# A change to a kernel

A Trainium2 kernel in raw Bass. Each change is traced through the code before it is run; then its result is given, and at the end why.

## The inputs

From the reference program:

~~~python
D_MODEL = 1024
BATCH = 1
SEQ = 512
DEPTH = 1
DEC_BATCH = 8
DEC_SEQ = 1
PAST_LEN = 1024
PAGE_SIZE = 128
MIX_WIDTH = D_MODEL
CONV_CH = MIX_WIDTH // 2
CONV_K = 31
HEAD_DIM = 64
N_HEADS = (MIX_WIDTH - CONV_CH) // HEAD_DIM
N_KV = 2
GQA_R = N_HEADS // N_KV
ROT_DIM = HEAD_DIM // 4
ROPE_THETA = 500000.0
CMP_LEN = 32
CMP_STRIDE = 16
CMP_HIDDEN = 2 * HEAD_DIM
SEL_BLOCK = 64
N_SEL = 16
WINDOW = 512
Q_BLOCK = 64
D_FF = 4 * D_MODEL
N_IN = 2 * CONV_CH + N_HEADS * HEAD_DIM + 6 * N_KV * HEAD_DIM + 3 * N_HEADS
EPS = 1e-6
NEG = -1e30
kernel_name = 'hymba_conformer_nsa_decode_step'
~~~

The reference program's inputs, by name, type and shape:

~~~text
x_prompt: float32 [1, 512, 1024]
x_sample: float32 [8, 1, 1024]
cache_k_cmp: float32 [1, 80, 128, 2, 64]
cache_v_cmp: float32 [1, 80, 128, 2, 64]
cache_k_sel: float32 [1, 80, 128, 2, 64]
cache_v_sel: float32 [1, 80, 128, 2, 64]
cache_k_win: float32 [1, 8, 512, 2, 64]
cache_v_win: float32 [1, 8, 512, 2, 64]
cache_conv: float32 [1, 8, 30, 512]
page_table: int32 [8, 8]
g_pre_mix: float32 [1, 1024]
w_in: float32 [1, 1024, 2328]
conv_w: float32 [1, 31, 512]
conv_b: float32 [1, 512]
conv_ln_g: float32 [1, 512]
conv_ln_b: float32 [1, 512]
cmp_k_w1: float32 [1, 32, 64, 128]
cmp_k_b1: float32 [1, 128]
cmp_k_w2: float32 [1, 128, 64]
cmp_k_pe: float32 [1, 32, 64]
cmp_v_w1: float32 [1, 32, 64, 128]
cmp_v_b1: float32 [1, 128]
cmp_v_w2: float32 [1, 128, 64]
cmp_v_pe: float32 [1, 32, 64]
w_out: float32 [1, 1024, 1024]
g_post_mix: float32 [1, 1024]
g_pre_ffn: float32 [1, 1024]
w_up: float32 [1, 1024, 4096]
w_down: float32 [1, 4096, 1024]
g_post_ffn: float32 [1, 1024]
~~~

## The kernel

This version passes the check below. Parts that the changes do not touch are left out, as marked.

~~~python
from contextlib import ExitStack
import numpy as np
import concourse.bass as bass
from concourse import mybir
F32 = mybir.dt.float32
F32R = mybir.dt.float32r
BF16 = mybir.dt.bfloat16
I32 = mybir.dt.int32
U32 = mybir.dt.uint32
ALU = mybir.AluOpType
ACT = mybir.ActivationFunctionType
AX = mybir.AxisListType
P = 128
D = 1024
KT = D // P
TP = 512
NS = 8
T = TP + NS
HT = T // 2
QT = TP // P
CH = 512
CT = CH // P
TAPS = 31
HD = 64
NH = 8
G = 2
R = NH // G
PAST = 1024
PAGE = 128
NPG = PAST // PAGE
WIN = 512
STRIDE = 16
NCH_S = PAST // STRIDE
NCH_P = TP // STRIDE
NBLK = PAST // 64
EPS = 1e-6
NEG = -1e30
B_CK, B_CV, B_IN, B_PK, B_PV, B_OUT, B_FFN = 0, 1, 2, 11, 12, 13, 17
N_BLOCKS = B_FFN + 32
N_Z = 18
BW = KT * 2 * P
V_GPRE, V_CB, V_LG, V_LB, V_GPOST, V_GPRE2, V_GPOST2 = 0, 8, 12, 16, 20, 28, 36
V_B1, V_CW, V_PE = 44, 46, 46 + CT * TAPS
N_VEC = V_PE + 32
C_ID, C_PERM, C_COS, C_SIN = 0, 128, 256, 256 + T
C_MASK = C_SIN + T
C_VIS = C_MASK + 128
C_VISB = C_VIS + 128
C_HM = C_VISB + 128
C_BM = C_HM + 24
C_RS = C_BM + 8
C_EB = C_RS + 64
C_OV = C_EB + 64
C_J = C_OV + 16
C_CI = C_J + 14
C_PAR = C_CI + 2
N_C = C_PAR + 2
ROPE = (1, 0, 1, 0, 1, 0, 1, 1, 1, 1)
TOKSLOT = {0: 0, 1: 1, 2: 2, 4: 3}
UNITS = [(r, g, br, i) for r in range(R) for g in range(G) for br in range(2) for i in range(QT)]
N_UNITS = len(UNITS)
NORM_AT = {5: (0, 1), 6: (2, 3, 4), 7: (5, 6, 7)}
LAG = 3
def SPLITS(b):
    return b + 1 if b < B_PK else b - 1
Y_DVE = [(k, slice(0, T)) for k in range(5)] + [(5, slice(0, HT))]
Y_POOL = [(6, slice(0, T)), (7, slice(0, T)), (5, slice(HT, T))]
DV_CMAX, DV_PN, DV_DROP, DV_SMAX, DV_WMAX, DV_PS, DV_P = 1, 11, 20, 22, 23, 29, 33
DP_PN, DP_IM1, DP_IM2, DP_PTS, DP_PT, DP_OT = 1, 2, 3, 4, 5, 6
PC_DONE = 10
TV_SUM, TV_XC = 3, 4
TV_NRM = TV_XC + CT + 1
def hymba_step(nc, A):
    ctx = ExitStack()
    with ctx:
        def psum(name):
            return ctx.enter_context(nc.psum_tensor(name, [P, 2, 512], F32))
        def sem(name):
            return ctx.enter_context(nc.semaphore(name))
        def region(*groups):
            out, most = {}, 0
            for group in groups:
                size = 0
                with ExitStack() as scope:
                    for name, shape, dt in group:
                        out[name] = scope.enter_context(nc.sbuf_tensor(name, shape, dt))
                        n = int(np.prod(shape[1:])) * (2 if dt == BF16 else 4)
                        size += -(-n // 32) * 32
                most = max(most, size)
            ctx.enter_context(nc.sbuf_tensor("space_of_" + groups[0][0][0], [P, most // 4], F32))
            return out
        def sb(name, shape, dt=F32):
            return ctx.enter_context(nc.sbuf_tensor(name, shape, dt))
        xT = sb("xT", [P, KT, T])
        wraw = [sb(f"wraw{i}", [P, BW]) for i in range(2)]
        wH = [sb(f"wH{i}", [P, BW], F32R) for i in range(2)]
        wL = [sb(f"wL{i}", [P, BW], F32R) for i in range(2)]
# ... lines 98 to 102 left out
        ident = sb("ident", [P, P])
# ... lines 104 to 117 left out
        actH = [(cH if k < CT else oH)[:, k % CT, :] for k in range(KT)]
        actL = [(cL if k < CT else oL)[:, k % CT, :] for k in range(KT)]
# ... lines 120 to 138 left out
        XW = 260
# ... lines 140 to 156 left out
        with ExitStack() as pre:
            for name, shape, dt in base:
                out[name] = pre.enter_context(nc.sbuf_tensor(name, shape, dt))
            with ExitStack() as scope:
                for name, shape, dt in cmp_:
                    out[name] = scope.enter_context(nc.sbuf_tensor(name, shape, dt))
            for name, shape, dt in mixer:
                out[name] = pre.enter_context(nc.sbuf_tensor(name, shape, dt))
            for group in (inproj, attn, tail):
                with ExitStack() as scope:
                    for name, shape, dt in group:
                        out[name] = scope.enter_context(nc.sbuf_tensor(name, shape, dt))
# ... lines 169 to 174 left out
        XH, XL = [out["XH0"], out["XH1"]], [out["XL0"], out["XL1"]]
# ... lines 176 to 179 left out
        KTb, Pb, PTb, Pc = [KTb0, KTb1], [Pb0, Pb1, Pb2, KTb0[:, 0:TP]], [PTb0, PTb1], KTb1[:, 0:1024]
        mixT = out["mixT"]
        sqb = [sq[0]] + [sq[1] if k % 2 else rb for k in range(1, KT)]
        hH, hL, fs, r2, rl0, rl1, h20, h21 = (out[n] for n, _, _ in ffn)
        rl, h2 = [rl0, rl1], [h20, h21]
        def C(c0, n, p0=0, p1=P):
            return cst[p0:p1, c0 - C_PERM:c0 - C_PERM + n]
        PA, PB, PR, PS = psum("PA"), psum("PB"), psum("PR"), psum("PS")
        PZ = [PA, PB]
        s_vec, s_cst, s_x, s_misc, s_wg, s_pt, s_us = (sem(n) for n in (
            "vec_loaded", "const_loaded", "x_loaded", "w2_loaded", "wg_loaded", "pt_loaded", "us_loaded"))
        s_raw = [sem(f"block_loaded{i}") for i in range(2)]
        s_whi, s_split, s_wgs = sem("block_hi"), sem("block_split"), sem("wg_split")
        s_init, s_initd, s_idx = sem("pool_init"), sem("dve_init"), sem("idx_ready")
        s_grp = sem("group_done")
        s_gmm = sem("gates_done")
        s_add, s_rh = sem("square_added"), sem("rinv_half")
        s_sq, s_st, s_std, s_rinv = sem("squared"), sem("mean_fed"), sem("std_ready"), sem("rinv_ready")
        s_nt, s_nh, s_nl = sem("norm_tmp"), sem("norm_hi"), sem("norm_lo")
        s_sig, s_u, s_z = sem("sigmoid_ready"), sem("glu_ready"), sem("z_ready")
# ... lines 200 to 205 left out
        s_rc = [sem(f"cmp_raw_loaded{i}") for i in range(4)]
        s_xt, s_xh, s_xl, s_pe, s_cmm = sem("x_turned"), sem("x_hi"), sem("x_lo"), sem("pe_col"), sem("cmp_unit")
# ... lines 208 to 220 left out
        s_S, s_mx, s_ex, s_pn, s_T, s_ev, s_pv, s_oh, s_ol = (sem(n) for n in (
            "att_scores", "att_max", "att_exp", "att_norm", "att_turned", "att_evac", "att_pv", "att_ohi", "att_olo"))
        s_sm = sem("att_small")
        s_tv, s_ta, s_tp = sem("tail_dve"), sem("tail_act"), sem("tail_pe")
        s_evt = sem("tile_evacuated")
# ... lines 226 to 229 left out
        s_h2, s_hh, s_hl = sem("h_squared"), sem("h_hi"), sem("h_lo")
        s_warm = sem("table_loaded")
        block = ctx.enter_context(nc.Block())
        NORMS = range(4)
# ... lines 234 to 248 left out
            def load(slot, b):
                sp.dma_start(wraw[slot][:, :], A_wblk[bass.ds(b, 1)].rearrange("o p n -> (o p) n"))\
                    .then_inc(s_raw[slot], 16)
# ... lines 252 to 274 left out
        def _(pool):
# ... lines 276 to 283 left out
            def split(b, s, raw_count, n_split, free_sem=None, free_count=0):
                pool.wait_ge(s_raw[s], raw_count)
                if free_sem is not None:
                    pool.wait_ge(free_sem, free_count)
                pool.tensor_tensor(wH[s][:, :], wraw[s][:, :], zero[:, :].broadcast_to([P, BW]), ALU.add)\
                    .then_inc(s_whi, 1)
                pool.wait_ge(s_whi, n_split)
                pool.tensor_tensor(wL[s][:, :], wraw[s][:, :], wH[s][:, :].bitcast(F32), ALU.subtract)\
                    .then_inc(s_split, 1)
            pools_c = [A["pool_kc"], A["pool_vc"]]
            def gather(u):
                kv, pr = divmod(u, 4)
                if u >= 4:
                    pool.wait_ge(s_xt, 4 * (u - 3))
                pool.indirect_dma_start(rawc[u % 4][:, :], None, pools_c[kv],
                                        bass.IndirectOffsetOnAxis(ap=idx[:, pr:pr + 1], axis=0))\
                    .then_inc(s_rc[u % 4], 16)
# ... lines 301 to 320 left out
            pool.wait_ge(s_wgs, 1)
            pool.tensor_tensor(wgL[:, :], wg[:, :], wgH[:, :].bitcast(F32), ALU.subtract).then_inc(s_wgs, 1)
            split(8, 0, 16 * 5, 9, s_grp, 10)
            split(9, 1, 16 * 5, 10, s_grp, 12)
# ... lines 325 to 327 left out
            def dec_load(i):
                kv, b = divmod(i, NS)
                pool.indirect_dma_start(rks[i % 2][:, :], None, pools_s[kv],
                                        bass.IndirectOffsetOnAxis(ap=idx[:, 4 + b:5 + b], axis=0))\
                    .then_inc(s_dec[i % 2], 16)
# ... lines 333 to 342 left out
            split(15, 1, 16 * 8, 14, s_grp, 20)
            split(16, 0, 16 * 9, 15, s_grp, 22)
            split(17, 1, 16 * 9, 16, s_grp, 24)
            for k in range(KT):
                pool.wait_ge(s_scaled, k + 1)
                pool.tensor_tensor(xT[:, k, :], xT[:, k, :], mixT[:, k, :], ALU.add).then_inc(s_res, 1)
            split(18, 0, 16 * 10, 17, s_grp, 26)
            with pool.Fori(0, (N_BLOCKS - 19) // 2) as i:
                for e in range(2):
                    split(19, 1 - e, 16 * (10 + i + e), 18 + 2 * i + e, s_grp, 28 + 4 * i + 2 * e)
            for k in range(1, 6):
                pool.wait_ge(s_fsq, k + 1)
                if k >= 2:
# ... lines 356 to 364 left out
        def _(act):
            def square(norm, k, src):
                if k >= 3:
                    act.wait_ge(s_add, 6 * norm + k - 2)
                act.activation(sqb[k][:, :].rearrange("p (a b) -> p a b", a=2) if norm == 1 else sqb[k][:, :],
                               src, ACT.Square).then_inc(s_sq, 1)
            def root(norm, mean):
                act.wait_ge(s_st, norm + 1)
                act.activation(rb[:, :].rearrange("p (a b) -> p a b", a=2), mean[:, :, 0:HT], ACT.Sqrt,
                               bias=epsc[:, :]).then_inc(s_std, 1)
            n_warm = [0]
            def load_table(f):
                act.wait_ge(s_init, 6)
                if n_warm[0]:
                    act.wait_ge(s_warm, n_warm[0])
                act.activation(warm[:, :], epsc[:, :], f).then_inc(s_warm, 1)
                n_warm[0] += 1
            def x_evac(u, i):
                act.wait_ge(s_xt, 4 * u + i + 1)
                act.activation(XH[u % 2][:, 2 * i:2 * i + 2, 0:256],
                               PR[:, i % 2, :].rearrange("p (j n) -> p j n", j=2), ACT.Copy).then_inc(s_xh, 1)
            def norm_hi(ks):
                for k in ks:
                    act.wait_ge(s_nt, k + 1)
                    act.activation(actH[k], sq[k % 2][:, :], ACT.Copy).then_inc(s_nh, 1)
            def gelu(u):
                kv = u // 4
                act.wait_ge(s_cmm, u + 1)
                act.wait_ge(s_bias, kv + 1)
                if u >= 2:
                    act.wait_ge(s_w2m, u - 1)
                act.activation(hc[u % 2][:, 0:256], PA[:, u % 2, 0:256], ACT.Gelu_apprx_tanh,
                               bias=biasc[:, kv:kv + 1]).then_inc(s_gelu, 1)
            act.dma_start(pt_i[:, :], A["pt_rep"]).then_inc(s_pt, 16)
            act.dma_start(C(C_CI, 2), A["consts"][:, C_CI:C_CI + 2]).then_inc(s_pt, 16)
            load_table(ACT.Gelu_apprx_tanh)
            act.wait_ge(s_raw[0], 16)
            act.activation(wH[0][:, :], wraw[0][:, :], ACT.Copy).then_inc(s_whi, 1)
            act.wait_ge(s_vec, 32)
            for u in range(8):
# ... lines 405 to 407 left out
                if pr == 0:
                    act.wait_ge(s_pei, 2)
                    act.activation(XH[u % 2][:, :, 256:258], vec[:, V_PE + 16 * kv:V_PE + 16 * kv + 16]
                                   .rearrange("p (a j) -> p j a", a=2), ACT.Copy).then_inc(s_pe, 1)
                for i in range(4):
                    x_evac(u, i)
                if 2 <= u < 5:
                    act.wait_ge(s_x, 16)
                    for k in range(3 * (u - 2), min(3 * (u - 1), KT)):
                        square(0, k, xT[:, k, :])
                if u == 4:
                    act.wait_ge(s_init, 6)
# ... lines 420 to 425 left out
            def tok_evac(c):
                act.wait_ge(s_tok, c + 1)
                dst = vtok[:, (c - 3) // 2] if c in (3, 5) else ktok[:, TOKSLOT[c]]
                act.activation(dst[:, 0:QT, :], PS[:, 0, :].rearrange("p (t d) -> p t d", t=QT), ACT.Copy)\
                    .then_inc(s_tokA, 1)
            def store_tok(c):
                act.wait_ge(s_tokA, c + 1)
                act.wait_ge(s_tokD, c + 1)
                src = vtok[:, (c - 3) // 2] if c in (3, 5) else ktok[:, TOKSLOT[c]]
                act.dma_start(A["p_rows"][c].rearrange("(t p) d -> p t d", p=P), src[:, 0:QT, :])\
                    .then_inc(s_kcd if c < 2 else s_tokst, 16)
                dst = A["s_rows"][c] if c < 4 else A["s_win"][c - 4][:, WIN - 1, :]
                act.dma_start(dst, src[0:NS, QT, :]).then_inc(s_tokst, 16)
            def kz_copies(bi, kfi):
                act.wait_ge(s_rope, kfi + 1)
                for g in range(G):
                    h = slice(g * HD, (g + 1) * HD)
                    act.activation(kz[h, bi, g, :], kf[kfi % 2][h, 0:TP], ACT.Copy).then_inc(s_kzc, 1)
                act.activation(knew[:, bi, :], kf[kfi % 2][:, TP:T], ACT.Copy).then_inc(s_kzc, 1)
            def prompt_chunks():
                act.wait_ge(s_rope, 1)
                act.wait_ge(s_z, 2)
                act.wait_ge(s_swp, 1)
                for kv, own in enumerate((kf[0], zr[1])):
                    for jj in range(2):
                        h = slice(jj * HD, (jj + 1) * HD)
                        for g, src in ((jj, own[h, 0:TP]), (1 - jj, PR[h, kv, :])):
                            act.activation(XP[h, kv, :, g * 32:(g + 1) * 32],
                                           src.rearrange("p (c t j) -> p t c j", t=8, j=2)[:, :, :, jj], ACT.Copy)\
                                .then_inc(s_xp, 1)
# ... lines 456 to 503 left out
            def window_load(i):
                kv, b = divmod(i, NS)
                if 2 <= i < NS + 2:
                    act.wait_ge(s_kt, 3 * (i - 1))
                elif i >= 2:
                    act.wait_ge(s_dpv, i - NS - 1)
                act.dma_start(rkw[i % 2][:, :], (A["win_k"], A["win_v"])[kv][b]).then_inc(s_win[i % 2], 16)
            def keys_evac(b):
                if b >= 2:
                    act.wait_ge(s_sc, b - 1)
                act.wait_ge(s_kt, 3 * b + 1)
                act.activation(KTb[b % 2][:, 0:512], PR[:, 0, :], ACT.Copy).then_inc(s_ktA, 1)
                act.wait_ge(s_kt, 3 * b + 3)
                act.activation(KTb[b % 2][:, 1024:1536], PS[:, 0, :], ACT.Copy).then_inc(s_ktA, 1)
                window_load(b + 2)
# ... lines 519 to 549 left out
            act.activation(PcT[:, :, :].rearrange("p c (i q) -> p i c q", i=QT),
                           PR[:, :, :].rearrange("p a (i c q) -> p (a i) c q", i=2, c=2), ACT.Copy).then_inc(s_cE, 1)
            window_load(NS + 7)
            for t in range(CT):
# ... lines 554 to 556 left out
                act.activation(sq[t % 2][:, :], yC[:, t, :], ACT.Silu, scale=vec[:, V_LG + t:V_LG + t + 1],
                               bias=vec[:, V_LB + t:V_LB + t + 1]).then_inc(s_ta, 1)
                act.wait_ge(s_ta, CT + 2 + 2 * t)
                act.activation(actH[t], sq[t % 2][:, :], ACT.Copy).then_inc(s_ta, 1)
            load_table(ACT.Exp)
            act.wait_ge(s_dpv, NS)
            act.activation(od[:, :].rearrange("p (a b) -> p a b", a=2), PA[0:8, :, :], ACT.Copy).then_inc(s_dA, 1)
            act.wait_ge(s_dP, DP_OT)
            for g in range(G):
                h = slice(g * HD, (g + 1) * HD)
                act.activation(oH[h, :, TP:T],
                               PS[h, 0, 0:64].rearrange("p (b g r) -> p g r b", b=NS, g=G)[:, g], ACT.Copy)\
                    .then_inc(s_dA, 1)
            for s in range(N_UNITS + LAG):
                if s < N_UNITS:
                    r, g, br, i = UNITS[s]
                    act.wait_ge(s_mx, s + 1)
                    if s >= 4:
                        act.wait_ge(s_T, s - 3)
                    act.activation(Pb[s % 4][:, 0:(i + 1) * P], PZ[s // 2 % 2][:, s % 2, 0:(i + 1) * P], ACT.Exp,
                                   bias=smx[:, s:s + 1], accum_out=sms[:, s:s + 1]).then_inc(s_ex, 1)
                if s >= LAG:
                    u = s - LAG
                    r, g, br, i = UNITS[u]
                    act.wait_ge(s_T, u + 1)
                    if u >= 2:
                        act.wait_ge(s_pv, u - 1)
                    act.activation(PTb[u % 2][:, 0:(i + 1) * P], PR[:, u % 2, 0:(i + 1) * P], ACT.Copy)\
                        .then_inc(s_ev, 1)
                if s >= 20 and s % 16 == 4 and s < N_UNITS:
                    rr = s // 16 - 1
                    act.wait_ge(s_pv, 16 * (rr + 1))
                    act.activation(actH[CT + rr][:, 0:TP], PS[:, rr % 2, :], ACT.Copy).then_inc(s_oh, 1)
            act.wait_ge(s_pv, N_UNITS)
            act.activation(actH[KT - 1][:, 0:TP], PS[:, 1, :], ACT.Copy).then_inc(s_oh, 1)
            load_table(ACT.Sqrt)
            for k in range(KT):
                act.wait_ge(s_grp, N_Z + k + 1)
                square(1, k, PZ[k % 2][:, :, 0:HT])
            root(1, PS)
            for k in range(KT):
                act.wait_ge(s_res, k + 1)
                act.activation(actH[k], xT[:, k, :], ACT.Copy, scale=vec[:, V_GPRE2 + k:V_GPRE2 + k + 1])\
                    .then_inc(s_nh, 1)
# ... lines 601 to 603 left out
            for fh in range(2):
                def hidden(j, c, h_dst):
                    f = 16 * fh + 4 * j + c
                    act.wait_ge(s_evt, 8 + 8 * fh + f + 1)
                    if not isinstance(j, int) or fh or f >= 2:
                        act.wait_ge(s_hl, f - 1)
                    act.activation(h2[c % 2][:, :], rl[c % 2][:, :], ACT.Square).then_inc(s_h2, 1)
                    act.wait_ge(s_h2, f + 1)
                    act.activation(h_dst, h2[c % 2][:, :], ACT.Copy).then_inc(s_hh, 1)
                if fh == 0:
                    for c in range(4):
                        hidden(0, c, hH[:, c, :])
                with act.Fori(1 - fh, 4) as j:
                    for c in range(4):
                        hidden(j, c, hH[:, bass.ds(4 * j + c, 1), :].rearrange("p o t -> p (o t)"))
            act.wait_ge(s_hl, 32)
            fsq = [rl0, h21, h20, h21, h20, h21, sq[0], sq[1]]
            for k in range(KT):
                act.wait_ge(s_evt, 8 + 48 - 8 + k + 1)
                if 3 <= k < 6:
                    act.wait_ge(s_acc, k - 2)
# ... lines 625 to 629 left out
        def _(dve):
            def chain(ins, sm, n):
                ins.then_inc(sm, 1)
                dve.wait_ge(sm, n)
            def add_square(norm, k):
                dve.wait_ge(s_sq, KT * norm + k + 1)
                if 6 * norm + k >= 2:
                    dve.wait_ge(s_add, 6 * norm + k - 1)
                dve.tensor_tensor(sq[0][:, :], sq[0][:, :], sqb[k][:, :], ALU.add).then_inc(s_add, 1)
            def rinv(norm):
                dve.wait_ge(s_std, norm + 1)
                dve.reciprocal(rb[:, :], rb[:, :]).then_inc(s_rinv, 1)
                dve.wait_ge(s_rinv, norm + 1)
            def norm_lo(k):
                dve.wait_ge(s_nh, k + 1)
                dve.tensor_tensor(actL[k], sq[k % 2][:, :], actH[k].bitcast(F32), ALU.subtract).then_inc(s_nl, 1)
            dve.wait_ge(s_vec, 32)
            for i, X in enumerate((XH[0], XH[1], XL[0], XL[1])):
                ins = dve.memset(X[:, :, 256:XW].bitcast(U32), 0)
                ins.then_inc(s_pei if i < 2 else s_pel, 1)
            dve.wait_ge(s_whi, 1)
            dve.tensor_tensor(wL[0][:, :], wraw[0][:, :], wH[0][:, :].bitcast(F32), ALU.subtract).then_inc(s_split, 1)
            def cmp_out_evac(u):
                kv, pr = divmod(u, 4)
                dve.wait_ge(s_w2m, u + 1)
                dst = vcS[:, pr, :] if kv else kcS[:, pr * P:(pr + 1) * P]
                dve.tensor_copy(dst, PS[:, u % 2, 0:P]).then_inc(s_w2e, 1)
            for u in range(8):
                kv, pr = divmod(u, 4)
                if pr == 0:
                    dve.wait_ge(s_pel, 2)
                    dve.wait_ge(s_pe, kv + 1)
                    dve.tensor_tensor(XL[u % 2][:, :, 256:258], vec[:, V_PE + 16 * kv:V_PE + 16 * kv + 16]
                                      .rearrange("p (a j) -> p j a", a=2), XH[u % 2][:, :, 256:258].bitcast(F32),
                                      ALU.subtract).then_inc(s_pec, 1)
                for i in range(4):
                    c = slice(2 * i, 2 * i + 2)
                    dve.wait_ge(s_xh, 4 * u + i + 1)
                    dve.tensor_tensor(XL[u % 2][:, c, 0:256], PR[:, i % 2, :].rearrange("p (j n) -> p j n", j=2),
                                      XH[u % 2][:, c, 0:256].bitcast(F32), ALU.subtract).then_inc(s_xl, 1)
                if 2 <= u < 5:
                    for k in range(max(3 * (u - 2), 1), min(3 * (u - 1), KT - 1)):
                        add_square(0, k)
                if u == 4:
                    dve.wait_ge(s_std, 1)
# ... lines 675 to 697 left out
            dve.wait_ge(s_cst, 32)
            dve.tensor_copy(identb[:, :], ident[:, :]).then_inc(s_initd, 1)
            dve.tensor_copy(maskb[:, :], C(C_MASK, P)).then_inc(s_initd, 1)
            dve.wait_ge(s_init2, 3)
# ... lines 702 to 724 left out
            def conv_some(n):
                for _ in range(n):
                    left = [t for t in range(CT) if taps_done[t] < TAPS]
                    if left:
                        conv(left[0], 1)
# ... lines 730 to 750 left out
            def tok_evac_s(c):
                dve.wait_ge(s_tok, c + 1)
                dst = vtok[0:NS, (c - 3) // 2] if c in (3, 5) else ktok[0:NS, TOKSLOT[c]]
                dve.tensor_copy(dst[:, QT, :], PS[0:NS, 1, 0:P]).then_inc(s_tokD, 1)
# ... lines 755 to 791 left out
            def keys_evac(b):
                if b >= 2:
                    dve.wait_ge(s_sc, b - 1)
                dve.wait_ge(s_kt, 3 * b + 2)
                dve.tensor_copy(KTb[b % 2][:, 512:1024], PR[:, 1, :]).then_inc(s_ktD, 1)
# ... lines 797 to 806 left out
            def v(ins):
                ins.then_inc(s_dV, 1)
                nv[0] += 1
                dve.wait_ge(s_dV, nv[0])
# ... lines 811 to 879 left out
            def tvi(ins, wait=True):
                ins.then_inc(s_tv, 1)
                tv[0] += 1
                if wait:
                    dve.wait_ge(s_tv, tv[0])
# ... lines 885 to 891 left out
            def cv(ins):
                ins.then_inc(s_cV, 1)
                nc_[0] += 1
                dve.wait_ge(s_cV, nc_[0])
# ... lines 896 to 934 left out
            for s in range(N_UNITS + 1):
# ... lines 936 to 951 left out
                if s >= 20 and s % 16 == 4 and s < N_UNITS:
                    rr = s // 16 - 1
                    dve.wait_ge(s_oh, rr + 1)
                    dve.tensor_tensor(actL[CT + rr][:, 0:TP], PS[:, rr % 2, :], actH[CT + rr][:, 0:TP].bitcast(F32),
                                      ALU.subtract).then_inc(s_ol, 1)
            dve.wait_ge(s_oh, R)
            dve.tensor_tensor(actL[KT - 1][:, 0:TP], PS[:, 1, :], actH[KT - 1][:, 0:TP].bitcast(F32), ALU.subtract)\
                .then_inc(s_ol, 1)
            for k in range(KT):
                dve.wait_ge(s_grp, N_Z + k + 1)
                dve.wait_ge(s_sq, KT + k + 1)
                if 1 <= k < KT - 1:
                    add_square(1, k)
                dve.tensor_scalar(mixT[:, k, :].rearrange("p (a b) -> p a b", a=2), PZ[k % 2][:, :, 0:HT],
                                  vec[:, V_GPOST + k:V_GPOST + k + 1], None, ALU.mult).then_inc(s_evt, 1)
            dve.wait_ge(s_evt, KT)
            rinv(1)
            for j in range(KT + 2):
# ... lines 970 to 975 left out
                                             in1=actH[k].bitcast(F32), op0=ALU.mult, op1=ALU.subtract)\
                        .then_inc(s_nl, 1)
            dve.wait_ge(s_out, 16 * 4)
            for k in range(1, KT - 1):
                add_square(2, k)
            dve.wait_ge(s_nl, 2 * KT)
            GB = 26
            for fh in range(2):
                with dve.Fori(0, 4) as j:
                    for c in range(4):
                        dve.wait_ge(s_grp, GB + 32 * fh + 4 * j + c + 1)
                        dve.tensor_scalar(rl[c % 2][:, :].rearrange("p (a b) -> p a b", a=2), PZ[c % 2][:, :, 0:HT],
                                          0.0, None, ALU.max).then_inc(s_evt, 1)
                        dve.wait_ge(s_hh, 16 * fh + 4 * j + c + 1)
                        dve.tensor_tensor(hL[:, bass.ds(4 * j + c, 1), :].rearrange("p o t -> p (o t)"),
                                          h2[c % 2][:, :],
                                          hH[:, bass.ds(4 * j + c, 1), :].rearrange("p o t -> p (o t)").bitcast(F32),
                                          ALU.subtract).then_inc(s_hl, 1)
                if fh == 0:
                    dve.wait_ge(s_std, 3)
                    dve.tensor_tensor(r2[:, :], rb[:, :], rb[:, :], ALU.mult).then_inc(s_r, 1)
# ... lines 997 to 999 left out
                with dve.Fori(0, 4) as mp:
                    dve.wait_ge(s_evt, 24 * fh + 24)
                    for c in range(2):
                        dve.wait_ge(s_grp, GB + 32 * fh + 16 + 4 * mp + 2 + c + 1)
                        f3 = fs[:, bass.ds(2 * mp + c, 1), :].rearrange("p o (a b) -> p (o a) b", a=2)
                        if fh == 0:
                            dve.tensor_copy(f3, PZ[c % 2][:, :, 0:HT]).then_inc(s_evt, 1)
                        else:
                            dve.tensor_tensor(f3, f3, PZ[c % 2][:, :, 0:HT], ALU.add).then_inc(s_r, 1)
                            dve.wait_ge(s_r, 2 * mp + c + 2)
                            dve.tensor_tensor(f3, f3, r2[:, :].rearrange("p (a b) -> p a b", a=2), ALU.mult)\
                                .then_inc(s_evt, 1)
            dve.wait_ge(s_evt, 8 + 48)
            rinv(3)
            dve.wait_ge(s_fg, KT)
# ... lines 1015 to 1023 left out
        def _(pe):
            def feed_mean(norm, dst):
                for i, (sm, n, src) in enumerate(((s_add, 6 * norm + 6, sq[0]), (s_sq, KT * (norm + 1), sq[1]))):
                    pe.wait_ge(sm, n)
                    for hf in range(2):
                        mm = pe.matmul(dst[:, hf, 0:HT], ones[:, 0, :], src[:, hf * HT:(hf + 1) * HT],
                                       start=(i == 0), stop=(i == 1))
                mm.then_inc(s_st, 1)
            def group(s, c, pz, src_h, src_l, k0=0, first=True, last=True, nk=KT):
                for hf in range(2):
                    cols = slice(hf * HT, (hf + 1) * HT)
                    for k in range(nk):
                        w = slice(k * 2 * P + c * P, k * 2 * P + (c + 1) * P)
                        for i, (W_, X_) in enumerate(((wH, src_h), (wH, src_l), (wL, src_h))):
                            mm = pe.matmul(pz[:, hf, 0:HT], W_[s][:, w], X_[k0 + k][:, cols],
                                           start=(first and k == 0 and i == 0),
                                           stop=(last and k == nk - 1 and i == 2))
                mm.then_inc(s_grp, 1)
            def first_group(s, pz):
                for k in range(KT):
                    pe.wait_ge(s_nl, KT + k + 1)
                    for i, (W_, X_) in enumerate(((wH, actH), (wH, actL), (wL, actH))):
                        for hf in range(2):
                            mm = pe.matmul(pz[:, hf, 0:HT], W_[s][:, k * 2 * P:k * 2 * P + P],
                                           X_[k][:, hf * HT:(hf + 1) * HT],
                                           start=(k == 0 and i == 0), stop=(k == KT - 1 and i == 2))
                mm.then_inc(s_grp, 1)
            def turn_unit(u):
                pe.wait_ge(s_rc[u % 4], 16 * (u // 4 + 1))
                raw = rawc[u % 4][:, :].rearrange("p (g n) -> p g n", g=G)
                for i in range(4):
                    f = 4 * u + i
                    if f >= 2:
                        pe.wait_ge(s_xl, f - 1)
                    for jj in range(2):
                        for g in range(G):
                            jp = 2 * i + jj
                            mm = pe.transpose(PR[:, f % 2, (jj * 2 + g) * P:(jj * 2 + g + 1) * P],
                                              raw[:, g, jp * P:(jp + 1) * P], ident[:, :])
                    mm.then_inc(s_xt, 1)
            def cmp_mm(u, between=None):
                kv, pr = divmod(u, 4)
                N = 258 if pr == 0 else 256
                s = B_CK + kv
                pe.wait_ge(s_split, s + 1)
                pe.wait_ge(s_xl, 4 * u + 4)
                if pr == 0:
                    pe.wait_ge(s_pec, kv + 1)
                if u >= 2:
                    pe.wait_ge(s_gelu, u - 1)
                for t in range(16):
                    if t == 8 and between is not None:
                        between()
                    w = slice(t * P, (t + 1) * P)
                    sh = t // 8
                    for i, (W_, X_) in enumerate(((wH, XH), (wH, XL), (wL, XH))):
                        mm = pe.matmul(PA[:, u % 2, 0:N], W_[s][:, w], X_[u % 2][:, t % 8, sh:sh + N],
                                       start=(t == 0 and i == 0), stop=(t == 15 and i == 2))
                mm.then_inc(s_cmm, 1)
# ... lines 1083 to 1095 left out
                                       start=True, stop=True)
                mm.then_inc(s_w2m, 1)
            pe.wait_ge(s_vec, 32)
            for u in range(9):
                if u < 8:
                    turn_unit(u)
                def feed():
                    pe.wait_ge(s_init, 6)
                    feed_mean(0, PB)
# ... lines 1105 to 1108 left out
            def rot(z, j):
                pe.wait_ge(s_z, z + 1)
                if j == 0:
                    pe.wait_ge(s_cst, 32)
                else:
                    pe.wait_ge(s_rot2, j)
                if j == 1:
                    pe.wait_ge(s_xp, 8)
                for hf in range(2):
                    mm = pe.matmul(PR[:, hf, 0:HT], C(C_PERM, P), zr[z % 3][:, hf * HT:(hf + 1) * HT],
                                   start=True, stop=True)
                mm.then_inc(s_rot, 1)
# ... lines 1121 to 1213 left out
            def key_scores(b):
                pe.wait_ge(s_ktA, 2 * b + 2)
                pe.wait_ge(s_ktD, b + 1)
                q = Qpad[:, b * 64:(b + 1) * 64]
                f, l = b == 0, b == NS - 1
                pe.matmul(PA[0:64, 0, :], q, KTb[b % 2][:, 0:512], start=f, stop=l)
                pe.matmul(PA[0:64, 1, :], q, KTb[b % 2][:, 512:1024], start=f, stop=l)
                pe.matmul(PB[0:64, 0, :], q, KTb[b % 2][:, 1024:1536], start=f, stop=l).then_inc(s_sc, 1)
# ... lines 1222 to 1312 left out
            for s in range(N_UNITS + LAG + 1):
# ... lines 1314 to 1322 left out
                if LAG <= s < N_UNITS + LAG:
# ... lines 1324 to 1328 left out
                    for j in range(i + 1):
                        mm = pe.transpose(PR[:, u % 2, j * P:(j + 1) * P], Pb[u % 4][:, j * P:(j + 1) * P], ident[:, :])
                    mm.then_inc(s_T, 1)
                if s > LAG:
                    u = s - LAG - 1
# ... lines 1334 to 1346 left out
            pe.wait_ge(s_ol, R)
            pe.wait_ge(s_ex, N_UNITS)
            for k in range(KT):
                b = B_OUT + k // 2
                pe.wait_ge(s_split, SPLITS(b))
                if k >= 2:
                    pe.wait_ge(s_evt, k - 1)
                group(b % 2, k % 2, PZ[k % 2], actH, actL)
            feed_mean(1, PS)
            pe.wait_ge(s_evt, KT)
            hHk, hLk = ([h_[:, k, :] for k in range(16)] for h_ in (hH, hL))
            for fh in range(2):
                for q in range(2):
                    pe.wait_ge(s_split, SPLITS(B_FFN) - 1 + 16 * fh + q + 1)
                    for c in range(2):
                        pe.wait_ge(s_evt, 24 * fh + 2 * q + c + 7)
                        if fh == 0 and q == 0 and c == 0:
                            first_group(B_FFN % 2, PZ[0])
                        else:
                            group((B_FFN + q) % 2, c, PZ[c], actH, actL)
                    if fh == 0 and q == 0:
                        feed_mean(2, PS)
                with pe.Fori(1, 4) as j:
                    for q in range(2):
                        pe.wait_ge(s_split, SPLITS(B_FFN) - 1 + 16 * fh + 2 * j + q + 1)
                        for c in range(2):
                            pe.wait_ge(s_evt, 24 * fh + 4 * j + 2 * q + c + 7)
                            group((B_FFN + q) % 2, c, PZ[c], actH, actL)
                with pe.Fori(0, 4) as mp:
                    for q in range(2):
                        s = (B_FFN + q) % 2
                        pe.wait_ge(s_split, SPLITS(B_FFN) - 1 + 16 * fh + 8 + 2 * mp + q + 1)
                        pe.wait_ge(s_hl, 16 * fh + 8 * q + 8)
                        for c in range(2):
                            if q == 0:
                                pe.wait_ge(s_evt, 24 * fh + 16 + 2 * mp + c + 7)
                            group(s, c, PZ[c], hHk, hLk, q * KT, q == 0, q == 1)
            pe.wait_ge(s_std, 3)
# ... lines 1385 to 1390 left out
def kernel(**inputs):
# ... lines 1392 to 1395 left out
    def tiles(w):
        return w.reshape(-1, P, w.shape[-1]).transpose(1, 0, 2)
    def fm(v):
        return v.reshape(-1, P).T
    def chunks(n):
        return x[n].reshape(-1, STRIDE, G, HD).transpose(0, 2, 1, 3).reshape(-1, STRIDE * P)
# ... lines 1402 to 1416 left out
    for fh in range(2):
# ... lines 1418 to 1450 left out
    def rows(m):
        return np.concatenate([m, np.zeros((P - m.shape[0], m.shape[1]))], 0).astype(f32)
    same = (r64[:, None] // 4 == r64[None, :] // 4)
    consts = np.concatenate(
        [np.eye(P), perm, cos, sin, mask, vis, np.where(vis, 0, NEG),
         rows(r64[:, None] % 8 == np.arange(24)[None, :] % 8), rows(r64[:, None] // 8 == np.arange(8)[None, :]),
         rows(same), rows(np.arange(8)[:, None] == r64[None, :] // 8), rows(ov),
         rows(np.tile(np.arange(1, 15), (64, 1))), np.stack([p % 8, p % 16, p // 8 % 2 == 0, p // 8 % 2 == 1], 1)], 1).astype(f32)
# ... lines 1459 to 1479 left out
    for name, v in ins.items():
        v = np.ascontiguousarray(v)
        arrays[name + "_dram"] = v
        A[name] = nc.dram_tensor(name + "_dram", v.shape, mybir.dt.from_np(v.dtype), kind="ExternalInput").ap()
    for name, shape in outs.items():
        A[name] = nc.dram_tensor(name + "_dram", shape, F32, kind="ExternalOutput").ap()
# ... lines 1486 to 1500 left out
~~~

## The check

Each version is built for the chip and then run in the instruction-level simulator with its race detector on. The run must end, and the outputs must be finite and agree with the reference within bounds. A version can fail by a data race, a semaphore race, a deadlock, NaN or inf, wrong values, a read of memory that it has not written, or a refusal by the build. The simulator fills memory that was never written with NaN and refuses most reads of bytes that still belong to an earlier tile.

## Change 1, to the kernel above

~~~diff
--- before.py
+++ after.py
@@ -193,6 +193,7 @@
         s_init, s_initd, s_idx = sem("pool_init"), sem("dve_init"), sem("idx_ready")
         s_grp = sem("group_done")
         s_gmm = sem("gates_done")
+        s_ahi = sem("block_hi_by_scalar")
         s_add, s_rh = sem("square_added"), sem("rinv_half")
         s_sq, s_st, s_std, s_rinv = sem("squared"), sem("mean_fed"), sem("std_ready"), sem("rinv_ready")
         s_nt, s_nh, s_nl = sem("norm_tmp"), sem("norm_hi"), sem("norm_lo")
@@ -346,10 +347,11 @@
             for k in range(KT):
                 pool.wait_ge(s_scaled, k + 1)
                 pool.tensor_tensor(xT[:, k, :], xT[:, k, :], mixT[:, k, :], ALU.add).then_inc(s_res, 1)
-            split(18, 0, 16 * 10, 17, s_grp, 26)
+            pool.wait_ge(s_ahi, 1)
+            pool.tensor_tensor(wL[0][:, :], wraw[0][:, :], wH[0][:, :].bitcast(F32), ALU.subtract).then_inc(s_split, 1)
             with pool.Fori(0, (N_BLOCKS - 19) // 2) as i:
                 for e in range(2):
-                    split(19, 1 - e, 16 * (10 + i + e), 18 + 2 * i + e, s_grp, 28 + 4 * i + 2 * e)
+                    split(19, 1 - e, 16 * (10 + i + e), 17 + 2 * i + e, s_grp, 28 + 4 * i + 2 * e)
             for k in range(1, 6):
                 pool.wait_ge(s_fsq, k + 1)
                 if k >= 2:
@@ -411,9 +413,9 @@
                                    .rearrange("p (a j) -> p j a", a=2), ACT.Copy).then_inc(s_pe, 1)
                 for i in range(4):
                     x_evac(u, i)
-                if 2 <= u < 5:
+                if 2 <= u < 4:
                     act.wait_ge(s_x, 16)
-                    for k in range(3 * (u - 2), min(3 * (u - 1), KT)):
+                    for k in range(4 * (u - 2), 4 * (u - 1)):
                         square(0, k, xT[:, k, :])
                 if u == 4:
                     act.wait_ge(s_init, 6)
@@ -568,13 +570,6 @@
                                PS[h, 0, 0:64].rearrange("p (b g r) -> p g r b", b=NS, g=G)[:, g], ACT.Copy)\
                     .then_inc(s_dA, 1)
             for s in range(N_UNITS + LAG):
-                if s < N_UNITS:
-                    r, g, br, i = UNITS[s]
-                    act.wait_ge(s_mx, s + 1)
-                    if s >= 4:
-                        act.wait_ge(s_T, s - 3)
-                    act.activation(Pb[s % 4][:, 0:(i + 1) * P], PZ[s // 2 % 2][:, s % 2, 0:(i + 1) * P], ACT.Exp,
-                                   bias=smx[:, s:s + 1], accum_out=sms[:, s:s + 1]).then_inc(s_ex, 1)
                 if s >= LAG:
                     u = s - LAG
                     r, g, br, i = UNITS[u]
@@ -583,6 +578,13 @@
                         act.wait_ge(s_pv, u - 1)
                     act.activation(PTb[u % 2][:, 0:(i + 1) * P], PR[:, u % 2, 0:(i + 1) * P], ACT.Copy)\
                         .then_inc(s_ev, 1)
+                if s < N_UNITS:
+                    r, g, br, i = UNITS[s]
+                    act.wait_ge(s_mx, s + 1)
+                    if s >= 4:
+                        act.wait_ge(s_T, s - 3)
+                    act.activation(Pb[s % 4][:, 0:(i + 1) * P], PZ[s // 2 % 2][:, s % 2, 0:(i + 1) * P], ACT.Exp,
+                                   bias=smx[:, s:s + 1], accum_out=sms[:, s:s + 1]).then_inc(s_ex, 1)
                 if s >= 20 and s % 16 == 4 and s < N_UNITS:
                     rr = s // 16 - 1
                     act.wait_ge(s_pv, 16 * (rr + 1))
@@ -594,6 +596,8 @@
                 act.wait_ge(s_grp, N_Z + k + 1)
                 square(1, k, PZ[k % 2][:, :, 0:HT])
             root(1, PS)
+            act.wait_ge(s_raw[0], 16 * 10)
+            act.activation(wH[0][:, :], wraw[0][:, :], ACT.Copy).then_inc(s_ahi, 1)
             for k in range(KT):
                 act.wait_ge(s_res, k + 1)
                 act.activation(actH[k], xT[:, k, :], ACT.Copy, scale=vec[:, V_GPRE2 + k:V_GPRE2 + k + 1])\
@@ -667,8 +671,8 @@
                     dve.wait_ge(s_xh, 4 * u + i + 1)
                     dve.tensor_tensor(XL[u % 2][:, c, 0:256], PR[:, i % 2, :].rearrange("p (j n) -> p j n", j=2),
                                       XH[u % 2][:, c, 0:256].bitcast(F32), ALU.subtract).then_inc(s_xl, 1)
-                if 2 <= u < 5:
-                    for k in range(max(3 * (u - 2), 1), min(3 * (u - 1), KT - 1)):
+                if 2 <= u < 4:
+                    for k in range(max(4 * (u - 2), 1), min(4 * (u - 1), KT - 1)):
                         add_square(0, k)
                 if u == 4:
                     dve.wait_ge(s_std, 1)
@@ -976,21 +980,30 @@
                                              in1=actH[k].bitcast(F32), op0=ALU.mult, op1=ALU.subtract)\
                         .then_inc(s_nl, 1)
             dve.wait_ge(s_out, 16 * 4)
-            for k in range(1, KT - 1):
-                add_square(2, k)
             dve.wait_ge(s_nl, 2 * KT)
             GB = 26
             for fh in range(2):
-                with dve.Fori(0, 4) as j:
+                def relu(j, c):
+                    dve.wait_ge(s_grp, GB + 32 * fh + 4 * j + c + 1)
+                    dve.tensor_scalar(rl[c % 2][:, :].rearrange("p (a b) -> p a b", a=2), PZ[c % 2][:, :, 0:HT],
+                                      0.0, None, ALU.max).then_inc(s_evt, 1)
+                def hidden_lo(j, c, hi, lo):
+                    dve.wait_ge(s_hh, 16 * fh + 4 * j + c + 1)
+                    dve.tensor_tensor(lo, h2[c % 2][:, :], hi.bitcast(F32), ALU.subtract).then_inc(s_hl, 1)
+                if fh == 0:
+                    relu(0, 0)
+                    relu(0, 1)
+                    for k in range(1, KT - 1):
+                        add_square(2, k)
                     for c in range(4):
-                        dve.wait_ge(s_grp, GB + 32 * fh + 4 * j + c + 1)
-                        dve.tensor_scalar(rl[c % 2][:, :].rearrange("p (a b) -> p a b", a=2), PZ[c % 2][:, :, 0:HT],
-                                          0.0, None, ALU.max).then_inc(s_evt, 1)
-                        dve.wait_ge(s_hh, 16 * fh + 4 * j + c + 1)
-                        dve.tensor_tensor(hL[:, bass.ds(4 * j + c, 1), :].rearrange("p o t -> p (o t)"),
-                                          h2[c % 2][:, :],
-                                          hH[:, bass.ds(4 * j + c, 1), :].rearrange("p o t -> p (o t)").bitcast(F32),
-                                          ALU.subtract).then_inc(s_hl, 1)
+                        if c >= 2:
+                            relu(0, c)
+                        hidden_lo(0, c, hH[:, c, :], hL[:, c, :])
+                with dve.Fori(1 - fh, 4) as j:
+                    for c in range(4):
+                        relu(j, c)
+                        hidden_lo(j, c, *(h_[:, bass.ds(4 * j + c, 1), :].rearrange("p o t -> p (o t)")
+                                          for h_ in (hH, hL)))
                 if fh == 0:
                     dve.wait_ge(s_std, 3)
                     dve.tensor_tensor(r2[:, :], rb[:, :], rb[:, :], ALU.mult).then_inc(s_r, 1)
@@ -1039,41 +1052,46 @@
                                            start=(first and k == 0 and i == 0),
                                            stop=(last and k == nk - 1 and i == 2))
                 mm.then_inc(s_grp, 1)
-            def first_group(s, pz):
+            def first_groups(s):
                 for k in range(KT):
                     pe.wait_ge(s_nl, KT + k + 1)
-                    for i, (W_, X_) in enumerate(((wH, actH), (wH, actL), (wL, actH))):
-                        for hf in range(2):
-                            mm = pe.matmul(pz[:, hf, 0:HT], W_[s][:, k * 2 * P:k * 2 * P + P],
-                                           X_[k][:, hf * HT:(hf + 1) * HT],
-                                           start=(k == 0 and i == 0), stop=(k == KT - 1 and i == 2))
-                mm.then_inc(s_grp, 1)
-            def turn_unit(u):
-                pe.wait_ge(s_rc[u % 4], 16 * (u // 4 + 1))
+                    for c in range(2):
+                        w = slice(k * 2 * P + c * P, k * 2 * P + (c + 1) * P)
+                        for i, (W_, X_) in enumerate(((wH, actH), (wH, actL), (wL, actH))):
+                            for hf in range(2):
+                                mm = pe.matmul(PZ[c][:, hf, 0:HT], W_[s][:, w], X_[k][:, hf * HT:(hf + 1) * HT],
+                                               start=(k == 0 and i == 0), stop=(k == KT - 1 and i == 2))
+                        if k == KT - 1:
+                            mm.then_inc(s_grp, 1)
+            def turn(u, i):
+                f = 4 * u + i
+                if i == 0:
+                    pe.wait_ge(s_rc[u % 4], 16 * (u // 4 + 1))
+                if f >= 2:
+                    pe.wait_ge(s_xl, f - 1)
                 raw = rawc[u % 4][:, :].rearrange("p (g n) -> p g n", g=G)
-                for i in range(4):
-                    f = 4 * u + i
-                    if f >= 2:
-                        pe.wait_ge(s_xl, f - 1)
-                    for jj in range(2):
-                        for g in range(G):
-                            jp = 2 * i + jj
-                            mm = pe.transpose(PR[:, f % 2, (jj * 2 + g) * P:(jj * 2 + g + 1) * P],
-                                              raw[:, g, jp * P:(jp + 1) * P], ident[:, :])
-                    mm.then_inc(s_xt, 1)
-            def cmp_mm(u, between=None):
+                for jj in range(2):
+                    for g in range(G):
+                        jp = 2 * i + jj
+                        mm = pe.transpose(PR[:, f % 2, (jj * 2 + g) * P:(jj * 2 + g + 1) * P],
+                                          raw[:, g, jp * P:(jp + 1) * P], ident[:, :])
+                mm.then_inc(s_xt, 1)
+            def cmp_mm(u, feed=None):
                 kv, pr = divmod(u, 4)
                 N = 258 if pr == 0 else 256
                 s = B_CK + kv
                 pe.wait_ge(s_split, s + 1)
-                pe.wait_ge(s_xl, 4 * u + 4)
                 if pr == 0:
                     pe.wait_ge(s_pec, kv + 1)
                 if u >= 2:
                     pe.wait_ge(s_gelu, u - 1)
                 for t in range(16):
-                    if t == 8 and between is not None:
-                        between()
+                    if t == 9 and feed is not None:
+                        feed()
+                    if t % 4 == 2 and u < 7:
+                        turn(u + 1, t // 4)
+                    if t < 8 and t % 2 == 0:
+                        pe.wait_ge(s_xl, 4 * u + t // 2 + 1)
                     w = slice(t * P, (t + 1) * P)
                     sh = t // 8
                     for i, (W_, X_) in enumerate(((wH, XH), (wH, XL), (wL, XH))):
@@ -1096,9 +1114,9 @@
                                        start=True, stop=True)
                 mm.then_inc(s_w2m, 1)
             pe.wait_ge(s_vec, 32)
+            for i in range(4):
+                turn(0, i)
             for u in range(9):
-                if u < 8:
-                    turn_unit(u)
                 def feed():
                     pe.wait_ge(s_init, 6)
                     feed_mean(0, PB)
@@ -1358,14 +1376,14 @@
             for fh in range(2):
                 for q in range(2):
                     pe.wait_ge(s_split, SPLITS(B_FFN) - 1 + 16 * fh + q + 1)
-                    for c in range(2):
-                        pe.wait_ge(s_evt, 24 * fh + 2 * q + c + 7)
-                        if fh == 0 and q == 0 and c == 0:
-                            first_group(B_FFN % 2, PZ[0])
-                        else:
+                    if fh == 0 and q == 0:
+                        first_groups(B_FFN % 2)
+                    else:
+                        for c in range(2):
+                            pe.wait_ge(s_evt, 24 * fh + 2 * q + c + 7)
                             group((B_FFN + q) % 2, c, PZ[c], actH, actL)
-                    if fh == 0 and q == 0:
-                        feed_mean(2, PS)
+                            if fh == 0 and c == 0:
+                                feed_mean(2, PS)
                 with pe.Fori(1, 4) as j:
                     for q in range(2):
                         pe.wait_ge(s_split, SPLITS(B_FFN) - 1 + 16 * fh + 2 * j + q + 1)
~~~

### Trace

1. Hunks in order.
- New semaphore `s_ahi`.
- Pool: `split(18, 0, …)` becomes a wait on `s_ahi` and the `wL[0]` subtract. The later `s_whi` counts start at 17 instead of 18.
- ScalarE: norm-0 squares go four per unit in u=2,3 (`sq`, `rb`, `s_sq`).
- ScalarE: in the unit loop the `PTb` evacuation now precedes the Exp.
- ScalarE: after `root(1, PS)`, a copy `wraw[0]` to `wH[0]` increments `s_ahi`.
- VectorE: `add_square(0, k)` is regrouped to match the squares.
- VectorE: `relu` and `hidden_lo` are split out. Two relus precede the norm-2 adds, and j=0 is peeled.
- TensorE: `first_groups` fills `PZ[0]` and `PZ[1]` together.
- TensorE: `turn(u, i)` is interleaved into `cmp_mm`, `s_xl` waits are finer, and the feed moves to t=9.
- TensorE: `feed_mean(2, PS)` moves behind the q=1, c=0 group.

2. Block 18: is `wH[0]` free when ScalarE writes it? The old guard was `s_grp` 26. Before the copy, ScalarE ran `act.wait_ge(s_grp, N_Z + k + 1)` up to k=7, which is 18+8=26. Output blocks 13 to 16 use slots 1,0,1,0, so group 26 ends block 16, the last reader of slot 0. Group 26 also follows `s_split` 15, so Pool's own read of `wH[0]` in split 16 has finished. The raw data is covered by `act.wait_ge(s_raw[0], 16 * 10)`, the old count.

3. Is Pool's subtract ordered? `pool.wait_ge(s_ahi, 1)` follows the copy, hence the load and `s_grp` 26, so `wraw[0]`, `wH[0]` and `wL[0]` are all safe. TensorE reads `wH[0]` after `s_split` 17, which Pool raises after seeing `s_ahi`; the chain reaches ScalarE's write. Operands are SBUF only, legal for Pool.

4. `s_whi` arithmetic: split(17) waited for 16. Block 18 no longer adds one, so the first loop trip makes 17 and waits for 17+0. At i=14, e=1 it is 17+29=46, the 30th added increment. The loop has (49-19)//2=15 trips, so the count agrees.

5. Can Pool and ScalarE deadlock here? Pool raises `s_res` for all k before waiting on `s_ahi`; ScalarE copies before waiting on `s_res`. Neither needs the other's later work. The copy does need load 10 of slot 0, and the sync engine's queue is left out in this area. Slot 0's raw bytes are free once block 16 is split, before group 25, so no printed cycle appears.

6. Norm-0 squares. u=2 squares k=0..3 and VectorE adds 1..3; u=3 squares 4..7 and adds 4..6. Square 3 reuses `sq[1]` after `s_add` 1, and add 1 needs only `s_sq` 2. Square 7 waits for `s_add` 5, add 5 waits for `s_sq` 6. Totals stay 8 and 6.

7. Compression turns. For u=0, t=2: `turn(1, 0)` has f=4 and waits for `s_xl` 3, from unit 0's third tile, whose turn was issued beforehand. t=6: f=5 waits for 4. t=10: f=6 waits for 5, which is tile (1,0), turned at t=2. t=14: f=7 waits for 6. For u=6, units 7's f=28..31 wait for 27..30; u=7 turns nothing. Each wait names tile f-2, the previous holder of bank f%2 of PR.

8. Do the matmuls see their chunks? Tile i gives chunks 2i and 2i+1; t=0,2,4,6 wait for 4u+1..4u+4, and t=8..15 reuse chunks already covered. Columns 256 and 257 are covered by `s_pec` for pr=0. Transposes go to PR and the feed to PB, while the open accumulation sits in PA, so by the Trainium skill's PSUM page no `first_mm` there clears PA's bits.

9. Is `XH[u % 2]` overwritten too early? Unit v's turns still follow all of `cmp_mm(v-2)` on TensorE. The Trainium skill's TensorE page states that matmuls complete in program order, so evacuation of unit v follows the last reader of that buffer.

10. Could the head of `cmp_mm(u)` now wait on something that needs unit u+1's turns? `s_pec` needs VectorE's iteration 0 or 4 only. Gathers wait at most for `s_xt` 16. The `s_gelu` u-1 wait needs gelu(u-2). The gelu call lines are left out; a cycle would need gelu to trail evacuation by three units, which no printed line shows.

11. The feed. `root(0, …)` and the VectorE wait `s_std` 1 sit at u=4. In the old order, a feed in `cmp_mm(4)` would have followed `turn_unit(5)`, which needs unit-5 evacuations behind that root if the root is at u=4; so the feed belongs to `cmp_mm(3)`. At its t=9 only turns (4,0) and (4,1) are out. That would stall if squares 6 and 7 still sat behind unit 4's evacuations. They are now in u=3, after tiles that are already turned, so the feed can proceed. The call line is unseen, as is whether it passes `feed` by position.

12. Exp order. At s=3 ScalarE waits for T(0), which needs normalisation of unit 0, hence `s_ex` 1: done at s=0. At s=20 it evacuates unit 17, needing exp 17, already issued, and `s_pv` 16. Units 15 and 16 are transposed earlier, and evacuation 15 was at s=18. The last trips only evacuate. Exp(s) waits for T(s-4), older than the T(s-3) just met. Scores of unit s use one of four banks, last read by exp(s-4), so T(s-3) does not depend on Exp(s) in any printed line.

13. `first_groups`: the removed waits were `s_evt` 7 and 8; `pe.wait_ge(s_evt, KT)` stands before the loop and gives 8. VectorE raised those after `s_sq` KT+k+1, so ScalarE's squares of PZ are done too. The four banks are separate, each with its own start. Increments give `s_grp` 27 then 28; the c=1 slice is k*256+128, as in `group`.

14. FFN head on VectorE. `relu(0,0)` and `relu(0,1)` wait for 27 and 28, which need `s_nl` 16, already produced by VectorE. Then come the adds. TensorE's q=1, c=0 group needs `s_evt` 9, from `relu(0,0)`, and `s_split` 17; then `feed_mean(2)` needs `s_add` 18 and `s_sq` 24. Neither requires `hidden`, so a `root(2, …)` ahead of `hidden` on ScalarE would still be released. The square lines for norm 2 are left out.

15. Buffers: `relu(0,2)` rewrites `rl[0]` after `s_hh` 2, hence after the square that read it. `s_evt` runs 9, 10, 11, 12 as before; TensorE's waits 9, 10, 11 match banks PZ[0], PZ[1], PZ[0]. `Fori(1 - fh, 4)` covers j=1..3 then 0..3, so 16 `s_hl` per half. hH is written by ScalarE before each `s_hh`, so `hidden_lo` has its input.

16. Weighing: every printed dependency closes. The riskiest new access is ScalarE's write of `wH[0]`, closed by its own wait for `s_grp` 26 and by `pool.wait_ge(s_ahi, 1)`. Residual risk lies in a cycle through the unseen gelu, feed-call or load lines. The forecast is a pass.

Verdict before the run: it passes the check (chance of passing: 85 in 100).

### Result

The version passed the check.

## Why change 1 passed

A near version failed with a semaphore race:

~~~text
SemaphoreRace: Activation (I-1218) increments semaphore 109:block_hi from 16 to 17 and is not ordered after Pool (I-343)'s wait for it >= 16, which can be met by Pool (I-341) (incremented it to 16) and also by this update: on hardware the wait may pass after either.
~~~

From that version to this one (the hunks that bear on the fault; 7 others are left out):

~~~diff
--- before.py
+++ after.py
@@ -194,4 +194,5 @@
         s_grp = sem("group_done")
         s_gmm = sem("gates_done")
+        s_ahi = sem("block_hi_by_scalar")
         s_add, s_rh = sem("square_added"), sem("rinv_half")
         s_sq, s_st, s_std, s_rinv = sem("squared"), sem("mean_fed"), sem("std_ready"), sem("rinv_ready")
@@ -344,12 +345,12 @@
             split(16, 0, 16 * 9, 15, s_grp, 22)
             split(17, 1, 16 * 9, 16, s_grp, 24)
-            pool.wait_ge(s_whi, 17)
-            pool.tensor_tensor(wL[0][:, :], wraw[0][:, :], wH[0][:, :].bitcast(F32), ALU.subtract).then_inc(s_split, 1)
             for k in range(KT):
                 pool.wait_ge(s_scaled, k + 1)
                 pool.tensor_tensor(xT[:, k, :], xT[:, k, :], mixT[:, k, :], ALU.add).then_inc(s_res, 1)
+            pool.wait_ge(s_ahi, 1)
+            pool.tensor_tensor(wL[0][:, :], wraw[0][:, :], wH[0][:, :].bitcast(F32), ALU.subtract).then_inc(s_split, 1)
             with pool.Fori(0, (N_BLOCKS - 19) // 2) as i:
                 for e in range(2):
-                    split(19, 1 - e, 16 * (10 + i + e), 18 + 2 * i + e, s_grp, 28 + 4 * i + 2 * e)
+                    split(19, 1 - e, 16 * (10 + i + e), 17 + 2 * i + e, s_grp, 28 + 4 * i + 2 * e)
             for k in range(1, 6):
                 pool.wait_ge(s_fsq, k + 1)
@@ -597,5 +598,5 @@
             root(1, PS)
             act.wait_ge(s_raw[0], 16 * 10)
-            act.activation(wH[0][:, :], wraw[0][:, :], ACT.Copy).then_inc(s_whi, 1)
+            act.activation(wH[0][:, :], wraw[0][:, :], ACT.Copy).then_inc(s_ahi, 1)
             for k in range(KT):
                 act.wait_ge(s_res, k + 1)
~~~

The easiest place to break is the count on `s_whi`. `split(17, 1, 16 * 9, 16, s_grp, 24)` raises it to 16 and waits for 16 before the subtract. ScalarE's new copy of block 18 is ordered after `s_grp` 26, hence after `s_split` 15. Nothing orders it after block 17's split, whose completion is `s_split` 16.

In the near version that copy ended in `.then_inc(s_whi, 1)`. Its increment could therefore arrive while Pool still waited for 16, and stand in for Pool's own. The message says this: Activation (I-1218) is not ordered after Pool (I-343)'s wait, which Pool (I-341) or that update can meet. Pool's later `pool.wait_ge(s_whi, 17)` could not repair the earlier wait.

Here the copy ends in `.then_inc(s_ahi, 1)` and Pool uses `pool.wait_ge(s_ahi, 1)`. In the printed code from split 17 on, only Pool raises `s_whi`, each time after its previous wait, and the loop's count drops to `17 + 2 * i + e`. The bytes are safe too: ScalarE's waits reach `s_grp` 26, after block 16's last read of `wH[0]`, and `s_raw[0]` reaches `16 * 10`.

The deciding rule, that an increment a wait did not count, and that could stand in for one it counted, must be ordered after that wait or after the increments it counted, is the one behind the message.

The trace in hindsight. The forecast was right. Steps 2 to 4 carry it: `s_grp` 26, `s_split` 15 and 17, and the last loop wait of 46 all recount correctly. The gap is in step 4, which checks only the sum on `s_whi`; no step asks whether ScalarE's increment could meet split 17's wait, so the reason for a separate semaphore goes unstated. Step 11 guesses at the left-out feed call and at the order around it, and steps 5, 10 and 14 lean on unseen load, gelu and norm-2 lines. The pass settles those doubts for the simulator: no deadlock occurred there. A run on the chip is not run.

To carry over. When a copy moves to another engine but keeps a shared counting semaphore, check that its increment is ordered after every earlier wait on that semaphore, or after the increments which that wait counted, not only that the totals agree. If it is not, a separate semaphore, with later counts lowered, closes it as here.
